# Semaphore waits for evacuating the adaLN modulation columns from PSUM bank 7 on the Vector engine

A Trainium2 kernel in raw Bass, reviewed for correctness before it was run.

## The reference

~~~python
import numpy as np
import jax
import jax.numpy as jnp
from jax import lax
D_MODEL = 1024
BATCH = 1
SEQ = 1024
DEPTH = 1
BRANCH_WIDTH = D_MODEL // 2
N_BRANCH = 3
FOX_HEAD_DIM = 64
FOX_HEADS = BRANCH_WIDTH // FOX_HEAD_DIM
FOX_BLOCK = 128
FOX_FORGET_BIAS = 2.0
ML_HEADS = 4
ML_DV = BRANCH_WIDTH // ML_HEADS
ML_DQK = ML_DV // 2
ML_CONV = 4
ML_CHUNK = 128
HG_HEADS = 4
HG_DV = BRANCH_WIDTH // HG_HEADS
HG_DK = 128
HG_CHUNK = 64
N_EXPERTS = 64
N_GROUPS = 8
TOPK_GROUPS = 4
TOP_K = 8
D_FF_EXPERT = D_MODEL // 4
D_FF_SHARED = D_MODEL // 4
ROUTE_SCALE = 2.5
MOE_BLOCK = 256
EPS = 1e-6
IN_SPLITS = (
    FOX_HEADS * FOX_HEAD_DIM, FOX_HEADS * FOX_HEAD_DIM, FOX_HEADS * FOX_HEAD_DIM, FOX_HEADS,
    2 * ML_HEADS * ML_DQK, ML_HEADS * ML_DV, ML_HEADS, ML_HEADS, ML_HEADS * ML_DV,
    HG_HEADS * HG_DK, HG_HEADS * HG_DK, HG_HEADS * HG_DV, HG_HEADS * HG_DV,
    N_BRANCH * D_MODEL,
)
D_IN = 3 * FOX_HEADS * FOX_HEAD_DIM + FOX_HEADS + 2 * ML_HEADS * ML_DQK + 2 * ML_HEADS * ML_DV + 2 * ML_HEADS + 2 * HG_HEADS * HG_DK + 2 * HG_HEADS * HG_DV + N_BRANCH * D_MODEL
kernel_name = "hybrid_fox_mlstm_hgrn2_moe_adaln"
def _rms(x):
    xf = x.astype(jnp.float32)
    return xf * lax.rsqrt(jnp.mean(xf * xf, axis=-1, keepdims=True) + EPS)
def _heads(a, n_heads):
    b, s, _ = a.shape
    return a.reshape(b, s, n_heads, -1).transpose(0, 2, 1, 3)
def _merge_heads(a):
    b, h, s, d = a.shape
    return a.transpose(0, 2, 1, 3).reshape(b, s, h * d)
def _to_chunks(a, chunk):
    b, h, s = a.shape[:3]
    return jnp.moveaxis(a.reshape(b, h, s // chunk, chunk, *a.shape[3:]), 2, 0)
def _from_chunks(a):
    nc, b, h, chunk = a.shape[:4]
    return jnp.moveaxis(a, 0, 2).reshape(b, h, nc * chunk, *a.shape[4:])
def _causal_depthwise_conv(x, w):
    width, ch = w.shape
    return lax.conv_general_dilated(
        x, w.astype(x.dtype)[:, None, :], window_strides=(1,), padding=[(width - 1, 0)],
        dimension_numbers=("NWC", "WIO", "NWC"), feature_group_count=ch)
def _forgetting_attention(q, k, v, logf):
    b, h, s, dh = q.shape
    cum = jnp.cumsum(logf, axis=-1)
    k_pos = jnp.arange(s)
    scale = dh ** -0.5
    def block(i):
        start = i * FOX_BLOCK
        qb = lax.dynamic_slice_in_dim(q, start, FOX_BLOCK, axis=2)
        fq = lax.dynamic_slice_in_dim(cum, start, FOX_BLOCK, axis=2)
        logits = jnp.einsum("bhtd,bhsd->bhts", qb, k).astype(jnp.float32) * scale
        logits = logits + fq[..., :, None] - cum[..., None, :]
        q_pos = start + jnp.arange(FOX_BLOCK)
        logits = jnp.where(k_pos[None, :] <= q_pos[:, None], logits, -jnp.inf)
        p = jax.nn.softmax(logits, axis=-1)
        return jnp.einsum("bhts,bhsd->bhtd", p.astype(v.dtype), v)
    out = lax.map(block, jnp.arange(s // FOX_BLOCK))
    return jnp.moveaxis(out, 0, 2).reshape(b, h, s, dh)
def _mlstm_chunkwise(q, k, v, i_pre, logf):
    b, h, s, dqk = q.shape
    dv = v.shape[-1]
    causal = jnp.tril(jnp.ones((ML_CHUNK, ML_CHUNK), dtype=bool))
    xs = tuple(_to_chunks(a, ML_CHUNK) for a in (q, k, v, i_pre, logf))
    def step(carry, xs_c):
        c_mat, n_vec, m_prev = carry
        qb, kb, vb, ib, fb = xs_c
        bcum = jnp.cumsum(fb, axis=-1)
        log_d = bcum[..., :, None] - bcum[..., None, :] + ib[..., None, :]
        log_d = jnp.where(causal, log_d, -jnp.inf)
        log_inter = bcum + m_prev[..., None]
        m_t = jnp.maximum(jnp.max(log_d, axis=-1), log_inter)
        w_intra = jnp.exp(log_d - m_t[..., None])
        w_inter = jnp.exp(log_inter - m_t)
        sc = jnp.einsum("bhtd,bhsd->bhts", qb, kb) * w_intra
        num = jnp.einsum("bhts,bhsv->bhtv", sc, vb) + w_inter[..., None] * jnp.einsum("bhtd,bhdv->bhtv", qb, c_mat)
        den = jnp.sum(sc, axis=-1) + w_inter * jnp.einsum("bhtd,bhd->bht", qb, n_vec)
        h_out = num / jnp.maximum(jnp.abs(den), jnp.exp(-m_t))[..., None]
        b_last = bcum[..., -1]
        log_w_in = b_last[..., None] - bcum + ib
        m_new = jnp.maximum(b_last + m_prev, jnp.max(log_w_in, axis=-1))
        w_in = jnp.exp(log_w_in - m_new[..., None])
        decay = jnp.exp(b_last + m_prev - m_new)
        c_mat = decay[..., None, None] * c_mat + jnp.einsum("bhs,bhsd,bhsv->bhdv", w_in, kb, vb)
        n_vec = decay[..., None] * n_vec + jnp.einsum("bhs,bhsd->bhd", w_in, kb)
        return (c_mat, n_vec, m_new), h_out
    init = (jnp.zeros((b, h, dqk, dv), jnp.float32), jnp.zeros((b, h, dqk), jnp.float32), jnp.zeros((b, h), jnp.float32))
    _, hs = lax.scan(step, init, xs)
    return _from_chunks(hs)
def _hgrn2_chunkwise(q, k, v, logf):
    b, h, s, dk = q.shape
    dv = v.shape[-1]
    causal = jnp.tril(jnp.ones((HG_CHUNK, HG_CHUNK), dtype=bool))
    xs = tuple(_to_chunks(a, HG_CHUNK) for a in (q, k, v, logf))
    def step(state, xs_c):
        qb, kb, vb, gb = xs_c
        a = jnp.cumsum(gb, axis=2)
        rel = a[:, :, :, None, :] - a[:, :, None, :, :]
        decay = jnp.exp(jnp.where(causal[:, :, None], rel, -jnp.inf))
        sc = jnp.einsum("bhtd,bhsd,bhtsd->bhts", qb, kb, decay)
        out = jnp.einsum("bhts,bhsv->bhtv", sc, vb) + jnp.einsum("bhtd,bhdv->bhtv", qb * jnp.exp(a), state)
        a_last = a[:, :, -1]
        state = jnp.exp(a_last)[..., None] * state + jnp.einsum("bhsd,bhsv->bhdv", kb * jnp.exp(a_last[:, :, None] - a), vb)
        return state, out
    _, outs = lax.scan(step, jnp.zeros((b, h, dk, dv), jnp.float32), xs)
    return _from_chunks(outs)
def _hybrid_mixer(h, w_in, fox_bf, fox_q_g, fox_k_g, mlstm_conv, mlstm_bi, mlstm_bf, mlstm_norm_g,
                  hgrn_lb, hgrn_norm_g, w_branch, w_out):
    dt = h.dtype
    b, s, _ = h.shape
    proj = h @ w_in
    split_idx = np.cumsum(IN_SPLITS)[:-1].tolist()
    (fq, fk, fv, ff, mqk, mv, mi, mf, mo, hf, hq, hi, hg, gates) = jnp.split(proj, split_idx, axis=-1)
    qh = (_rms(_heads(fq, FOX_HEADS)) * fox_q_g).astype(dt)
    kh = (_rms(_heads(fk, FOX_HEADS)) * fox_k_g).astype(dt)
    logf_fox = jax.nn.log_sigmoid(ff.astype(jnp.float32) + fox_bf).transpose(0, 2, 1)
    y_fox = _merge_heads(_forgetting_attention(qh, kh, _heads(fv, FOX_HEADS), logf_fox))
    qk = jax.nn.silu(_causal_depthwise_conv(mqk, mlstm_conv))
    mq, mk = jnp.split(qk, 2, axis=-1)
    i_pre = (mi.astype(jnp.float32) + mlstm_bi).transpose(0, 2, 1)
    logf_ml = jax.nn.log_sigmoid(mf.astype(jnp.float32) + mlstm_bf).transpose(0, 2, 1)
    hm = _mlstm_chunkwise(_heads(mq, ML_HEADS), _heads(mk, ML_HEADS) * (ML_DQK ** -0.5), _heads(mv, ML_HEADS), i_pre, logf_ml)
    y_ml = (jax.nn.sigmoid(mo.astype(jnp.float32)) * _merge_heads(_rms(hm)) * mlstm_norm_g).astype(dt)
    fz = _heads(hf, HG_HEADS).astype(jnp.float32)
    lb = hgrn_lb.reshape(HG_HEADS, HG_DK)[None, :, None, :]
    logf_hg = jnp.logaddexp(jnp.log(lb), jnp.log1p(-lb) + jax.nn.log_sigmoid(fz))
    k_hg = (1.0 - lb) * jax.nn.sigmoid(-fz)
    q_hg = jax.nn.silu(_heads(hq, HG_HEADS))
    oh = _hgrn2_chunkwise(q_hg, k_hg, _heads(hi, HG_HEADS), logf_hg)
    y_hg = (_merge_heads(_rms(oh)) * hgrn_norm_g * jax.nn.silu(hg.astype(jnp.float32))).astype(dt)
    g = jax.nn.sigmoid(gates).reshape(b, s, N_BRANCH, D_MODEL)
    merged = g[:, :, 0] * (y_fox @ w_branch[0]) + g[:, :, 1] * (y_ml @ w_branch[1]) + g[:, :, 2] * (y_hg @ w_branch[2])
    return merged @ w_out
def _moe_ffn(h, router_w, router_bias, w1, w3, w2, ws1, ws3, ws2):
    t, d = h.shape
    scores = jax.nn.sigmoid((h @ router_w).astype(jnp.float32))
    choice = scores + router_bias
    grp_score = lax.top_k(choice.reshape(t, N_GROUPS, N_EXPERTS // N_GROUPS), 2)[0].sum(-1)
    _, grp_idx = lax.top_k(grp_score, TOPK_GROUPS)
    grp_mask = jnp.any(grp_idx[:, :, None] == jnp.arange(N_GROUPS)[None, None, :], axis=1)
    masked = jnp.where(jnp.repeat(grp_mask, N_EXPERTS // N_GROUPS, axis=1), choice, -jnp.inf)
    _, idx = lax.top_k(masked, TOP_K)
    wts = jnp.take_along_axis(scores, idx, axis=-1)
    wts = wts / jnp.sum(wts, axis=-1, keepdims=True) * ROUTE_SCALE
    n_assign = t * TOP_K
    flat_e = idx.reshape(n_assign)
    order = jnp.argsort(flat_e)
    sorted_e = flat_e[order]
    tok = (order // TOP_K).astype(jnp.int32)
    counts = jax.ops.segment_sum(jnp.ones((n_assign,), jnp.int32), flat_e, num_segments=N_EXPERTS)
    padded = (counts + MOE_BLOCK - 1) // MOE_BLOCK * MOE_BLOCK
    pad_end = jnp.cumsum(padded)
    pad_start = pad_end - padded
    start = jnp.cumsum(counts) - counts
    dest = pad_start[sorted_e] + jnp.arange(n_assign) - start[sorted_e]
    n_blocks = -(-n_assign // MOE_BLOCK) + N_EXPERTS
    n_rows = n_blocks * MOE_BLOCK
    row_tok = jnp.full((n_rows,), t, jnp.int32).at[dest].set(tok)
    row_w = jnp.zeros((n_rows,), jnp.float32).at[dest].set(wts.reshape(n_assign)[order])
    blk_exp = jnp.minimum(jnp.searchsorted(pad_end, jnp.arange(n_blocks) * MOE_BLOCK, side="right"), N_EXPERTS - 1)
    h_pad = jnp.concatenate([h, jnp.zeros((1, d), h.dtype)], axis=0)
    def body(y, xs_b):
        rt, rw, e = xs_b
        xb = h_pad[rt]
        hid = jax.nn.silu(xb @ w1[e]) * (xb @ w3[e])
        ob = (hid @ w2[e]) * rw[:, None]
        return y.at[rt].add(ob.astype(y.dtype)), None
    y, _ = lax.scan(body, jnp.zeros((t + 1, d), h.dtype),
                    (row_tok.reshape(n_blocks, MOE_BLOCK), row_w.reshape(n_blocks, MOE_BLOCK), blk_exp))
    shared = (jax.nn.silu(h @ ws1) * (h @ ws3)) @ ws2
    return y[:t] + shared
def setup_inputs(seed: int = 0) -> dict:
    key = jax.random.key(seed)
    ks = jax.random.split(key, 32)
    f32 = jnp.float32
    D = D_MODEL
    def nrm(k, shape, scale):
        return jax.random.normal(k, shape, f32) * scale
    return {
        "x": nrm(ks[0], (BATCH, SEQ, D), 1.0),
        "c": nrm(ks[1], (BATCH, D), 1.0),
        "ada_w": nrm(ks[2], (DEPTH, D, 6 * D), 0.5 * D ** -0.5),
        "ada_b": nrm(ks[3], (DEPTH, 6 * D), 0.02),
        "norm1_g": 1.0 + nrm(ks[4], (DEPTH, D), 0.05),
        "norm2_g": 1.0 + nrm(ks[5], (DEPTH, D), 0.05),
        "w_in": nrm(ks[6], (DEPTH, D, D_IN), D ** -0.5),
        "fox_bf": FOX_FORGET_BIAS + nrm(ks[7], (DEPTH, FOX_HEADS), 0.5),
        "fox_q_g": 1.0 + nrm(ks[8], (DEPTH, FOX_HEAD_DIM), 0.05),
        "fox_k_g": 1.0 + nrm(ks[9], (DEPTH, FOX_HEAD_DIM), 0.05),
        "mlstm_conv": nrm(ks[10], (DEPTH, ML_CONV, 2 * ML_HEADS * ML_DQK), ML_CONV ** -0.5),
        "mlstm_bi": nrm(ks[11], (DEPTH, ML_HEADS), 0.1),
        "mlstm_bf": jnp.linspace(3.0, 6.0, ML_HEADS, dtype=f32)[None, :] + nrm(ks[12], (DEPTH, ML_HEADS), 0.1),
        "mlstm_norm_g": 1.0 + nrm(ks[13], (DEPTH, ML_HEADS * ML_DV), 0.05),
        "hgrn_lower_bounds": nrm(ks[14], (DEPTH, HG_HEADS * HG_DK), 0.1),
        "hgrn_norm_g": 1.0 + nrm(ks[15], (DEPTH, HG_HEADS * HG_DV), 0.05),
        "w_branch": nrm(ks[16], (DEPTH, N_BRANCH, BRANCH_WIDTH, D), BRANCH_WIDTH ** -0.5),
        "w_out": nrm(ks[17], (DEPTH, D, D), D ** -0.5),
        "router_w": nrm(ks[18], (DEPTH, D, N_EXPERTS), D ** -0.5),
        "router_bias": nrm(ks[19], (DEPTH, N_EXPERTS), 0.01),
        "exp_w1": nrm(ks[20], (DEPTH, N_EXPERTS, D, D_FF_EXPERT), D ** -0.5),
        "exp_w3": nrm(ks[21], (DEPTH, N_EXPERTS, D, D_FF_EXPERT), D ** -0.5),
        "exp_w2": nrm(ks[22], (DEPTH, N_EXPERTS, D_FF_EXPERT, D), D_FF_EXPERT ** -0.5),
        "sh_w1": nrm(ks[23], (DEPTH, D, D_FF_SHARED), D ** -0.5),
        "sh_w3": nrm(ks[24], (DEPTH, D, D_FF_SHARED), D ** -0.5),
        "sh_w2": nrm(ks[25], (DEPTH, D_FF_SHARED, D), D_FF_SHARED ** -0.5),
    }
def reference(x, c, ada_w, ada_b, norm1_g, norm2_g, w_in, fox_bf, fox_q_g, fox_k_g, mlstm_conv, mlstm_bi,
              mlstm_bf, mlstm_norm_g, hgrn_lower_bounds, hgrn_norm_g, w_branch, w_out, router_w, router_bias,
              exp_w1, exp_w3, exp_w2, sh_w1, sh_w3, sh_w2):
    b, s, d = x.shape
    dt = x.dtype
    cond = jax.nn.silu(c)
    lb_all = jnp.cumsum(jax.nn.softmax(hgrn_lower_bounds.astype(jnp.float32), axis=0), axis=0)
    lb_all = lb_all - lb_all[0]
    for l in range(DEPTH):
        mod = (cond @ ada_w[l] + ada_b[l])[:, None, :]
        sh1, sc1, g1, sh2, sc2, g2 = jnp.split(mod, 6, axis=-1)
        h = (_rms(x) * norm1_g[l] * (1.0 + sc1) + sh1).astype(dt)
        mixed = _hybrid_mixer(h, w_in[l], fox_bf[l], fox_q_g[l], fox_k_g[l], mlstm_conv[l], mlstm_bi[l],
                              mlstm_bf[l], mlstm_norm_g[l], lb_all[l], hgrn_norm_g[l], w_branch[l], w_out[l])
        x = x + g1 * mixed
        h = (_rms(x) * norm2_g[l] * (1.0 + sc2) + sh2).astype(dt)
        y = _moe_ffn(h.reshape(b * s, d), router_w[l], router_bias[l], exp_w1[l], exp_w3[l], exp_w2[l],
                     sh_w1[l], sh_w3[l], sh_w2[l]).reshape(b, s, d)
        x = x + g2 * y
    return x
_drawn_inputs = setup_inputs
def setup_inputs(seed=0):
    import zlib
    import numpy as np
    out = dict(_drawn_inputs(seed))
    spreads = {}
    factors = {'fox_q_g': 5.725,
     'fox_k_g': 4.974,
     'mlstm_bi': 8.0,
     'mlstm_norm_g': 4.455,
     'hgrn_norm_g': 3.579}
    for name, (base, spread) in spreads.items():
        noise = np.random.default_rng([zlib.crc32(name.encode()), seed]).standard_normal(out[name].shape)
        drawn = base * np.exp(spread * noise) if base else spread * noise
        out[name] = jnp.asarray(drawn.astype(out[name].dtype))
    for name, factor in factors.items():
        out[name] = (out[name] * factor).astype(out[name].dtype)
    return out
~~~

## The kernel before

This version failed with a data race:

~~~text
PsumBankConflict: PSUM bank conflict (core 0): DVE READ(psum) and the earlier PE WRITE(psum) both use PSUM bank 7, partitions 0-31, and nothing orders them: the earlier instruction is PE instruction #113 and engine DVE is only synchronized with PE instructions through #109. Two engines may not access one 2048-byte PSUM bank within the same 32-partition quadrant at the same time, reads included and whether or not their bytes overlap (here partitions 0-127 on PE and 0-127 on DVE): the bank is one single-ported RAM per partition and the hardware does not arbitrate. On trn2 the NEFF runs to completion and NRT reports TRAINIUM_NC_ERROR_TYPE_PSUM_COLLISION (NRT_EXEC_COMPLETED_WITH_ERR, code 1004), a colliding read can return corrupted data and a colliding Activation or DVE write is mostly dropped; measured for every pairing of a PE write, an Activation read or write and a DVE read or write in one block, clean across quadrants and across banks. Order the two with a semaphore wait, or put them on different banks. (neuron-cc's scheduler fences such pairs, in a pass concourse does not run; Tile serializes the accesses to each PSUM bank.)
Prior Instruction I-2281 :  PE Matmult out=[dt.float32@psum_set+3599:[[4096, 128], [1, 1]]] in=[dt.float32@ones_set:[[128, 128], [1, 1]], dt.float32@mem_set+48000:[[48128, 128], [1, 128]]] start_tensor_calc=True stop_tensor_calc=True tile_size=(128, 128) tile_position=(0, 0)  update:S[s_mod]++1
[cut]
~~~

Parts that the change does not touch are left out, as marked.

~~~python
from contextlib import ExitStack
import concourse.bass as bass
from concourse import mybir
F32 = mybir.dt.float32
I32 = mybir.dt.int32
U32 = mybir.dt.uint32
BF16 = mybir.dt.bfloat16
ALU = mybir.AluOpType
ACT = mybir.ActivationFunctionType
AX = mybir.AxisListType
P = 128
BW = 512
EPS = 1e-6
NEG = -1.0e30
FAR = 2048
HALF = 64
WIDE = 256
def layer_kernel(nc, a, out):
    T, D = a["x"].shape[1:]
    NT, KD = T // P, D // P
    FH, FD = a["fox_bf"].shape[1], a["fox_q_g"].shape[1]
    MH = a["mlstm_bi"].shape[1]
    W = FH * FD
    MV = W // MH
    MQ = MV // 2
    HH = W // P
    TAPS = a["mlstm_conv"].shape[1]
    NE = a["router_w"].shape[2]
    NG, TOPG, TOPK, ROUTE = 8, 4, 8, 2.5
    GE = NE // NG
    FF = a["exp_w1"].shape[3]
    FK = FF // P
# ... lines 33 to 40 left out
    with ctx:
        sb = lambda name, shape, dt=F32: ctx.enter_context(nc.sbuf_tensor(name, shape, dt))
        sem = lambda name: ctx.enter_context(nc.semaphore(name))
        dram = lambda name, shape: nc.dram_tensor(name, shape, F32, kind="Internal").ap()
# ... lines 45 to 51 left out
        psum = ctx.enter_context(nc.psum_tensor("psum", [P, 8, BW], F32))
        bank = lambda b: psum[:, b, :]
        banks = lambda b, n, **kw: psum[:, b:b + n, :].rearrange("p b n -> p (b n)")
        HT_N, RING_N = KD * T, 3 * 8 * BW
# ... lines 56 to 93 left out
        R = [view(12288 + 1024 * j, T) for j in range(10)]
# ... lines 95 to 145 left out
        NI = NE + NE // 2
# ... lines 147 to 159 left out
        UP_N, DOWN_N = 2 * KD * FF, FK * D
        DOWN_AT = 4 * UP_N
# ... lines 162 to 178 left out
        NV = NI + 8 - NE
        past, over, items = view(12000, NV)[0:NE, :], view(12040, 4)[0:NE, :], view(12048, 3, NV)[0:NE]
        TBLOCKS = ["fv", "fq", "fk", "mqk", "mv", "mo", "hf", "hq", "hi", "hg"]
        NADA, NLATE = 4, 4 * D // (BW // 2)
# ... lines 183 to 186 left out
        NDMA = {"sh0": 2}
        ADA = (0, 2, 1, 3)
        TRANSPOSED = {3, 6, 7} | set(range(10, 16))
        NU, U_B = 8 * 16, 24
        FSTEPS = FH // 2 * NT
        FOX_FIRST, FOX_FILL = 2, ((1, 1), (1, 1, 1))
        CONV_FILL = [2, 2, 2, 1]
        ML_FILL, ML_LAST = [1, 2, 1], 3
        HG_FILL = [8, 1, 1, 1, 1, 1, 1, 1, 0, 1, 1, 3]
        FOX_HALVES = FOX_FIRST + FSTEPS // 2 * sum(sum(f) for f in FOX_FILL)
# ... lines 197 to 201 left out
        U_C = U_B + 2 + FOX_HALVES // 2
# ... lines 203 to 211 left out
        R_MQK, R_MV, R_MO, R_HF, R_HQ, R_HI, R_HG, R_G = (8 * j for j in range(8))
        early = ExitStack()
        whole, sem = sem, lambda name: early.enter_context(nc.semaphore(name))
# ... lines 215 to 220 left out
        s_ada, s_part = whole("s_ada"), sem("s_part")
        s_mod, s_modc, s_a1 = sem("s_mod"), sem("s_modc"), sem("s_a1")
        s_ss, s_w0, s_dg, s_xt, s_xea, s_xed, s_hA, s_hD = (
            sem(n) for n in ("s_ss", "s_w0", "s_dg", "s_xt", "s_xea", "s_xed", "s_hA", "s_hD"))
# ... lines 225 to 313 left out
        RMS_ONE = -2.0 ** 13
# ... lines 315 to 695 left out
        def _(pe):
# ... lines 697 to 708 left out
            def ada_columns(j):
# ... lines 710 to 712 left out
                for c in range(4):
                    mm = t.matmul(psum[:, 7, 4 * ADA[j] + c:4 * ADA[j] + c + 1], part[j % 2][:, c * P:(c + 1) * P], ones[:, 0:1],
                                  start=True, stop=True)
                mm.then_inc(s_mod, 1)
            def late_columns(b):
                pe.wait_ge(s_late, b + 1)
                for c in range(2):
                    mm = t.matmul(psum[:, 7, 256 + 2 * b + c:257 + 2 * b + c], late[b % 2][:, c * P:(c + 1) * P], ones[:, 0:1],
                                  start=True, stop=True)
                mm.then_inc(s_mod, 1)
            def project_half(u, z):
                q, v = divmod(u, 8)
# ... lines 725 to 1292 left out
        def _(act):
# ... lines 1294 to 1315 left out
            for j in range(4):
                act.wait_ge(s_adm, j + 1)
                if j >= 2:
                    act.wait_ge(s_mod, j - 1)
                s.activation(part[j % 2], bank(4 + j % 2), ACT.Copy).then_inc(s_part, 1)
                if j < 2:
# ... lines 1322 to 1383 left out
            def fox_turned(n, z, hd):
                N = min(4, fox_place(n)[1] + 1 - 4 * z)
# ... lines 1386 to 1423 left out
                act.wait_ge(m_w, c + 1)
                s.activation(mw, mw, ACT.Exp).then_inc(m_e, 1)
            def ml_inter(c):
                act.wait_ge(m_B, c + 1)
                if c >= 1:
                    act.wait_ge(m_y, c)
                for h in range(MH):
                    o = (h // 2) * (MV + 1)
                    ins = s.activation(mnum[:, h, :], psum[:, (4, 7)[h % 2], o:o + MV + 1], ACT.Copy, scale=mcol[:, 1, c, h:h + 1])
                ins.then_inc(m_in, 1)
            def ml_turned(c):
                act.wait_ge(m_yt, c + 1)
                s.activation(yTm[:, :, c * P:(c + 1) * P], bank(5).rearrange("p (j n) -> p j n", j=4), ACT.Copy).then_inc(m_yc, 1)
            for c in range(NT):
                ml_exp(c)
                fill(ML_FILL[0] + ML_FILL[1])
                if c >= 1:
                    ml_turned(c - 1)
                fill(ML_FILL[2])
                ml_inter(c)
            def head_gate(h):
                z = hln[h]
                link(s.activation(z, hz, ACT.Abs))
                link(s.activation(z, z, ACT.Exp, scale=-1.0))
                s.activation(z, z, ACT.Ln, bias=1.0).then_inc(h_ab, 1)
            act.wait_ge(m_y, 2)
            act.wait_ge(h_zq, 32)
            head_gate(0)
            fill(ML_LAST)
            link(s.activation(hq, hq, ACT.Silu))
            ml_turned(NT - 1)
            for h in range(HH):
                if h == 0:
                    act.wait_ge(h_vg, 32)
                    link(s.activation(hg, hg, ACT.Silu))
                else:
                    act.wait_ge(h_zq, 32 * (h + 1))
                    act.wait_ge(h_vg, 32 * (h + 1))
                    s.activation(hq, hq, ACT.Silu)
                    link(s.activation(hg, hg, ACT.Silu))
                    head_gate(h)
                fill(HG_FILL[0] // 2)
                act.wait_ge(h_lf, h + 1)
                s.activation(hk, hk, ACT.Exp).then_inc(h_k, 1)
                act.wait_ge(h_a, h + 1)
                s.activation(hqe, ha, ACT.Exp).then_inc(h_ea, 1)
                act.wait_ge(h_d, h + 1)
                s.activation(hkd, hkd, ACT.Exp).then_inc(h_de, 1)
                for step in range(12):
                    if step < 7:
                        act.wait_ge(h_x, 7 * h + step + 1)
                        s.activation(hE[step % 2], hE[step % 2], ACT.Exp).then_inc(h_e, 1)
                    fill(HG_FILL[step] - (HG_FILL[0] // 2 if step == 0 else 0))
                    if step == 8:
                        act.wait_ge(h_kt, h + 1)
                        s.activation(hkT, psum[:, 4:6, :].rearrange("p b n -> p (b n)"), ACT.Copy).then_inc(h_kc, 1)
                act.wait_ge(h_yt, h + 1)
                s.activation(yTh[:, h, :], psum[:, 6:8, :].rearrange("p b n -> p (b n)"), ACT.Copy).then_inc(h_yc, 1)
            for n in range(48):
                act.wait_ge(s_g[n % 3], 16 * (n // 3 + 1))
                s.activation(gt[n % 3], gt[n % 3], ACT.Sigmoid).then_inc(s_gs, 1)
            up_bank = lambda i: (0, 1, 2)[i - 5] if i >= 5 else 2
            def squares(i):
                act.wait_ge(s_x2, i + 1)
                if i >= 1:
                    act.wait_ge(s_sq, i)
                s.activation(h2[i % 2], x2[i % 5], ACT.Square, accum_out=stat[:, 32 + i:33 + i]).then_inc(s_sq, 1)
            def rows_copy(i):
                act.wait_ge(s_h2t, i + 1)
                s.activation(h2T[:, :, i * P:(i + 1) * P], psum[:, 4:6, :].rearrange("p b (k n) -> p (b k) n", k=4), ACT.Copy).then_inc(s_h2c, 1)
            def scores(i):
                act.wait_ge(s_rt, i + 1)
                if i >= 1:
                    act.wait_ge(s_sel, i)
                s.activation(sco, psum[:, 6, 0:NE], ACT.Sigmoid).then_inc(s_sg, 1)
            def shared_silu(i):
                act.wait_ge(s_H, i + 1)
                if i >= 1:
                    act.wait_ge(s_hd, i)
                s.activation(sgm, bank(up_bank(i))[:, 0:FF], ACT.Silu).then_inc(s_si, 1)
            def shared_copy(i):
                act.wait_ge(s_ht, i + 1)
                if i >= 1:
                    act.wait_ge(s_sO, i)
                s.activation(shT.rearrange("p k n -> p (k n)"), psum[:, 3, 0:FF], ACT.Copy).then_inc(s_hc, 1)
            for i in range(NT):
                if i >= 4:
                    shared_copy(i - 4)
                if i >= 1:
                    rows_copy(i - 1)
                squares(i)
                if i >= 1:
                    scores(i - 1)
                if i >= 3:
                    shared_silu(i - 3)
            rows_copy(7)
            scores(7)
            shared_silu(5)
            shared_copy(4)
            shared_copy(5)
            shared_silu(6)
            shared_silu(7)
            shared_copy(6)
            shared_copy(7)
            def rows_turned(j, half):
                s.activation(xgT[:, 4 * half:4 * half + 4, P * j:P * (j + 1)], bank(2 * j + half).rearrange("p (k n) -> p k n", n=P),
                             ACT.Copy).then_inc((e_xTa, e_xTb)[half][j], 1)
            def silu(j):
                s.activation(sg[:, j, :], bank(4 + j)[:, 0:FF], ACT.Silu).then_inc(e_si[j], 1)
            def hidden_turned(j, p, n):
                s.activation(hidT[p][:, :, P * j:P * j + n], psum[:, 5, FF * j:FF * j + 2 * n].rearrange("p (f n) -> p f n", f=FK), ACT.Copy).then_inc(e_hc[j], 1)
            act.wait_ge(s_ya, NT - 1)
            act.wait_ge(s_tab, 1)
            act.wait_ge(e_clear, 1)
            for x in (*e_xTa, *e_xTb, *e_si, *e_hc):
                act.sem_inc(x, 1)
            second, wide = Count(act, "second"), Count(act, "wide")
            def copy_second():
                second.up()
                second.wait(e_Ta[1])
                rows_turned(1, 0)
                second.wait(e_Tb[1])
                rows_turned(1, 1)
            def copy_first(now):
                act.wait_ge(e_Ta[0], now)
                rows_turned(0, 0)
                act.wait_ge(e_Tb[0], now)
                rows_turned(0, 1)
            with act.If(tokens(act, 0) > P):
                copy_second()
            act.nop()
            copy_first(1)
            def act_item(it, q):
                i = 4 * it + q
                n, n_next = tokens(act, i), tokens(act, i + 1)
                now = act.snap(i + 2)
                act.wait_ge(e_H[0], now)
                silu(0)
                with act.If(n > P):
                    wide.up()
                    wide.wait(e_H[1])
                    silu(1)
                act.nop()
                with act.If(n_next > P):
                    copy_second()
                act.nop()
                with act.If(n_next > 0):
                    copy_first(now)
                act.nop()
                with act.If(n > HALF):
                    with act.If(n > P):
                        wide.wait(e_hT[1])
                        hidden_turned(0, q % 2, P)
                        with act.If(n > P + HALF):
                            hidden_turned(1, q % 2, P)
                        with act.Else():
                            hidden_turned(1, q % 2, HALF)
                        act.nop()
                    with act.Else():
                        act.wait_ge(e_hT[0], now)
                        hidden_turned(0, q % 2, P)
                    act.nop()
                with act.Else():
                    act.wait_ge(e_hT[0], now)
                    hidden_turned(0, q % 2, HALF)
                act.nop()
            with act.Fori(0, NI // 4) as it:
                with act.If(tokens(act, 4 * it) > 0):
                    for q in range(4):
                        with act.If(tokens(act, 4 * it + q) > 0):
                            act_item(it, q)
                        act.nop()
                act.nop()
        @block.vector
        def _(dve):
            v = nc.vector
            link = Chain(dve, s_dve)
            dve.wait_ge(s_iota, 3)
            v.tensor_copy(col_i[:, :], tI)
            v.tensor_copy(tok[:, :], tokI)
            v.tensor_scalar(dump[:, :], sI[:, 0:1], float(T), None, ALU.add)
            link(v.tensor_tensor(xI, sI, tI, ALU.bitwise_xor))
            dve.wait_ge(s_pconst, 4)
            for l in range(7):
                if l == 1:
                    dve.wait_ge(s_vt, 1)
                    v.tensor_copy(vcol[:, :], psum[:, 6, 0:88]).then_inc(s_vc, 1)
                link(v.tensor_scalar(shI, xI, l, None, ALU.logical_shift_right))
                link(v.tensor_scalar(eqf, shI, 1.0, None, ALU.is_equal))
                link(v.tensor_tensor(levels[:, l, :], eqf, upper[:, :], ALU.mult))
            v.tensor_copy(levels[:, 7, :], ident[:, :]).then_inc(s_dconst, 1)
            def diagonals(half):
                dve.wait_ge(s_ss, 4 * half + 4)
                rms_scale(link, stat[:, 4 * half:4 * half + 4], D, stat[:, 8 + 4 * half:12 + 4 * half])
                for i in range(4 * half, 4 * half + 4):
                    v.tensor_scalar(rdiag[:, i, :], ident[:, :], stat[:, 8 + i:9 + i], None, ALU.mult).then_inc(s_dg, 1)
            dve.wait_ge(s_vc, 1)
            diagonals(0)
            def mod_columns(j):
                dve.wait_ge(s_mod, (1, 2, 4, 4)[j])
            def mod_columns(j):
                dve.wait_ge(s_mod, j + 1)
                c = 4 * ADA[j]
                v.tensor_tensor(mod[:, c:c + 4], psum[:, 7, c:c + 4], vcol[:, c:c + 4], ALU.add).then_inc(s_modc, 1)
            def scale_columns(lo):
                v.scalar_tensor_tensor(out=a1[:, lo:lo + 4], in0=mod[:, 8 + lo:12 + lo], scalar=1.0, in1=vcol[:, 48 + lo:52 + lo],
                                       op0=ALU.add, op1=ALU.mult).then_inc(s_a1, 1)
            def scale_x(k, half):
                x = hT[:, k, half * BW:(half + 1) * BW]
                return v.tensor_scalar(x, x, a1[:, k:k + 1], mod[:, k:k + 1], ALU.mult, ALU.add)
            def late_sums(b):
                dve.wait_ge(s_ada, 16 * (b + 1))
                if b >= 2:
                    dve.wait_ge(s_mod, NADA + b - 1)
                y = late[b % 2]
                c = lambda k: vcol[:, 64 + k:65 + k]
                link(v.tensor_scalar(y, adax[:, 0, :], c(0), None, ALU.mult))
                for k in range(1, KD):
                    ins = v.scalar_tensor_tensor(out=y, in0=adax[:, k, :], scalar=c(k), in1=y, op0=ALU.mult, op1=ALU.add)
                    if k < KD - 1:
                        link(ins)
                ins.then_inc(s_late, 1)
            for i in range(NT):
                dve.wait_ge(s_xt, i + 1)
                v.tensor_copy(hT[:, 4:8, i * P:(i + 1) * P], bank(2 * (i % 2) + 1).rearrange("p (k n) -> p k n", k=4)).then_inc(s_xed, 1)
                if i == 3:
                    diagonals(1)
                if i in (5, 7):
                    mod_columns((i - 5) // 2)
            dve.wait_ge(s_modc, 2)
            scale_columns(0)
            dve.wait_ge(s_a1, 1)
            dve.wait_ge(s_xea, NT)
            for half in range(2):
                for k in range(3):
                    ins = scale_x(k, half)
                ins.then_inc(s_hD, 1)
            mod_columns(2)
            mod_columns(3)
            dve.wait_ge(s_modc, 4)
            scale_columns(4)
            dve.wait_ge(s_a1, 2)
            for half in range(2):
                for k in range(4, 7):
                    ins = scale_x(k, half)
                ins.then_inc(s_hD, 1)
            dve.wait_ge(s_cond, 1)
            v.tensor_copy(vcol[:, 64:72].unsqueeze(2), condp[:, :, 0:1]).then_inc(s_vc, 1)
            dve.wait_ge(s_nd, 16 * 7)
            link(v.tensor_scalar(gq[:, :], gq[:, :], FD ** -0.5, None, ALU.mult))
            dve.wait_ge(s_rows, 1)
            wide = lambda c0, n: psum[c0:c0 + n, 4:6, :].rearrange("p b n -> p (b n)")
            r = lambda j, n=MH: R[j][0:n, :]
            for j, c0, n in ((0, 0, FH), (3, 32, MH), (4, 64, MH)):
                v.tensor_scalar(r(j, n), wide(c0, n), bias[c0:c0 + n, :], None, ALU.add).then_inc(s_zr, 1)
            dve.wait_ge(s_zr, 3)
            link(v.tensor_copy(r(7), r(3)))
            dve.sem_inc(s_lr, 2)
            def log_gate(j, l, o, n):
                link(v.scalar_tensor_tensor(out=r(o, n), in0=r(j, n), scalar=0.0, in1=r(l, n), op0=ALU.min, op1=ALU.subtract))
            dve.wait_ge(s_er, 1)
            log_gate(0, 1, 0, FH)
            link(v.memset(r(8, FH), 1.0))
            link(v.tensor_tensor_scan(out=r(2, FH), data0=r(8, FH), data1=r(0, FH), initial=0.0, op0=ALU.mult, op1=ALU.add))
            v.tensor_scalar(r(2, FH), r(2, FH), -1.0, None, ALU.mult).then_inc(s_fr, 1)
            dve.wait_ge(s_er, 2)
            log_gate(4, 3, 4, MH)
            link(v.tensor_tensor_scan(out=r(3), data0=r(8), data1=r(4), initial=0.0, op0=ALU.mult, op1=ALU.add))
            link(v.tensor_tensor(r(5), r(7), r(3), ALU.subtract))
            link(v.tensor_tensor_scan(out=r(4), data0=r(5), data1=r(5), initial=0.0, op0=ALU.max, op1=ALU.max))
            link(v.tensor_tensor(r(8), r(3), r(4), ALU.add))
            M3 = r(4).rearrange("p (c t) -> p c t", t=P)
            E0 = R[0][0:MH, 0:NT]
            E1 = R[0][0:MH, NT:2 * NT]
            link(v.memset(R[0][0:MH, 0:1], 0.0))
            link(v.tensor_copy(R[0][0:MH, 1:NT], M3[:, 0:NT - 1, P - 1:P].rearrange("p c o -> p (c o)")))
            link(v.tensor_copy(E1, M3[:, :, P - 1:P].rearrange("p c o -> p (c o)")))
            spread = lambda x: x.unsqueeze(2).to_broadcast([MH, NT, P])
            c3 = lambda x: x.rearrange("p (c t) -> p c t", t=P)
            link(v.tensor_tensor(c3(r(6)), spread(E0), M3, ALU.subtract))
            link(v.tensor_tensor(c3(r(9)), c3(r(5)), spread(E1), ALU.subtract))
            link(v.tensor_tensor(R[1][0:MH, 0:NT], E0, E1, ALU.subtract))
            link(v.tensor_scalar(r(7), r(4), -1.0, None, ALU.mult))
            dve.sem_inc(s_mr, 2)
            def normalise(u):
                gain = (gq, gk)[u // 8]
                x, y = raw[u % 2], qn[u % 2]
                x3, y3 = (z.rearrange("p (h d) -> p h d", d=FD) for z in (x, y))
                dve.wait_ge(s_ev, u + 9)
                if u >= 2:
                    dve.wait_ge(s_qt, u - 1)
                link(v.tensor_tensor(sqb, x, x, ALU.mult))
                link(v.tensor_reduce(stat[:, 24:24 + FH], sqb.rearrange("p (h d) -> p h d", d=FD), AX.X, ALU.add))
                rms_scale(link, stat[:, 24:24 + FH], FD, stat[:, 24:24 + FH])
                link(v.tensor_tensor(y3, x3, stat[:, 24:24 + FH].unsqueeze(2).to_broadcast([P, FH, FD]), ALU.mult))
                v.tensor_tensor(y3, y3, gain[:, :].unsqueeze(1).to_broadcast([P, FH, FD]), ALU.mult).then_inc(s_qn, 1)
            for u in range(16):
                normalise(u)
            def fox_max(n, hd):
                j, i = fox_place(n)
                nb, p, c = ncb[(j + 1) % 2][hd], pl[n % 2][hd], 2 * (n % 2) + hd
                if i == NT - 1:
                    dve.wait_ge(s_nc[j % 2], 32 * (j // 2 + 1))
                last = nb[:, i * P:(i + 1) * P]
                link(v.tensor_tensor(last, last, foxmask[:, :], ALU.add))
                if n >= 2:
                    dve.wait_ge(s_T, 2 * fox_count[n - 1])
                m = lambda z: stat[:, 40 + 2 * hd + z:41 + 2 * hd + z]
                for z in range(fox_chunks(n)):
                    q, c0 = fox_count[n] + z, BW * z
                    c1 = min(c0 + BW, P * (i + 1))
                    dve.wait_ge(s_S, q + 1)
                    ins = v.tensor_tensor_reduce(p[:, c0:c1], psum[:, 2 + 2 * (q % 2) + hd, 0:c1 - c0], nb[:, c0:c1], 1.0, -3.0e38,
                                                 ALU.add, ALU.max, m(z))
                link(ins)
                v.tensor_scalar(stat[:, 16 + c:17 + c], m(0), m(fox_chunks(n) - 1), -1.0, ALU.max, ALU.mult).then_inc(s_pl, 1)
            def fox_normalise(n, hd):
                N, c = P * (fox_place(n)[1] + 1), 2 * (n % 2) + hd
                dve.wait_ge(s_fe, 2 * n + hd + 1)
                link(v.reciprocal(stat[:, 44 + hd:45 + hd], stat[:, 20 + c:21 + c]))
                x = pl[n % 2][hd][:, 0:N]
                v.tensor_scalar(x, x, stat[:, 44 + hd:45 + hd], None, ALU.mult).then_inc(s_p, 1)
            dve.wait_ge(s_vc, 2)
            for n in range(FSTEPS):
                for hd in range(2):
                    fox_max(n, hd)
                for hd in range(2):
                    fox_normalise(n, hd)
                if n % 2 == 1:
                    late_sums(n // 2)
            dve.wait_ge(s_mod, NADA + NLATE)
            v.tensor_tensor(mod[:, 16:48], psum[:, 7, 256:288], vcol[:, 16:48], ALU.add).then_inc(s_modc, 1)
            dve.wait_ge(s_modc, NADA + 1)
            dve.wait_ge(s_y, FSTEPS)
            link(v.scalar_tensor_tensor(out=mod[:, 32:40], in0=mod[:, 32:40], scalar=1.0, in1=vcol[:, 56:64], op0=ALU.add, op1=ALU.mult))
            v.tensor_scalar(mod[:, 32:40], mod[:, 32:40], 1.0 / RMS_ONE, None, ALU.mult).then_inc(s_modc, 1)
            dve.wait_ge(s_pad, 2)
            for j in range(4):
                dve.wait_ge(s_cin[j % 2], 16 * (j // 2 + 1))
                tap = lambda w: vcol[:, 72 + 4 * w + j:73 + 4 * w + j]
                x, y = conv_in[j % 2], mqkT[:, j, :]
                link(v.tensor_scalar(y, x[:, 0:T], tap(0), None, ALU.mult))
                for w in range(1, TAPS):
                    ins = v.scalar_tensor_tensor(out=y, in0=x[:, w:w + T], scalar=tap(w), in1=y, op0=ALU.mult, op1=ALU.add)
                    if w < TAPS - 1:
                        link(ins)
                ins.then_inc(s_cv, 1)
            dve.wait_ge(s_rd, 64)
            b3 = lambda x: x.unsqueeze(2).to_broadcast([P, MH, P])
            M1 = MV + 1
            def ml_weights(c):
                dve.wait_ge(s_nm[c % 2], 16 * (c // 2 + 1))
                link(v.tensor_tensor(mw, nmb[c % 2], b3(mcol[:, 0, c, :]), ALU.add))
                v.tensor_scalar(mw, mw, 0.0, None, ALU.min).then_inc(m_w, 1)
            ml_weights(0)
            for c in range(NT):
                dve.wait_ge(m_ST, c + 1)
                kt = psum[:, 3, 0:MH * MQ].rearrange("p (h d) -> p h d", d=MQ)
                v.tensor_tensor(mkw, kt, mcol[:, 3, c, :].unsqueeze(2).to_broadcast([P, MH, MQ]), ALU.mult).then_inc(m_kw, 1)
                dve.wait_ge(m_k, c + 1)
                for b in range(2):
                    ins = v.tensor_tensor(msc[:, b::2, :], psum[:, (4, 7)[b], 0:2 * P].rearrange("p (j n) -> p j n", j=2), mw[:, b::2, :], ALU.mult)
                ins.then_inc(m_sc, 1)
                if c + 1 < NT:
                    dve.wait_ge(m_sc, c + 1)
                    ml_weights(c + 1)
                dve.wait_ge(m_B, c + 1)
                if c == 0:
                    dve.wait_ge(s_pad, 4)
                for h in range(MH):
                    b, j = MQ * (h % 2), h // 2
                    ins = v.scalar_tensor_tensor(out=mC[b:b + MQ, j, :], in0=mC[b:b + MQ, j, :], scalar=mdec[b:b + MQ, h, c:c + 1],
                                                 in1=psum[b:b + MQ, 3, j * M1:(j + 1) * M1], op0=ALU.mult, op1=ALU.add)
                ins.then_inc(m_st, 1)
                dve.wait_ge(m_in, c + 1)
                for j in range(2):
                    ins = v.tensor_tensor(mnum[:, 2 * j:2 * j + 2, :], mnum[:, 2 * j:2 * j + 2, :],
                                          psum[:, 5 + j, 0:2 * M1].rearrange("p (h n) -> p h n", h=2), ALU.add)
                ins.then_inc(m_num, 1)
                dve.wait_ge(m_num, c + 1)
                den = stat[:, 44:44 + MH]
                dsum = mnum[:, :, MV:M1]
                link(v.scalar_tensor_tensor(out=den.unsqueeze(2), in0=dsum, scalar=-1.0, in1=dsum, op0=ALU.mult, op1=ALU.max))
                link(v.tensor_tensor(den, den, mcol[:, 2, c, :], ALU.max))
                link(v.reciprocal(den, den))
                if c >= 1:
                    dve.wait_ge(m_yt, c)
                else:
                    dve.wait_ge(s_mos, 1)
                m3, y3 = mtmp.rearrange("p (h n) -> p h n", h=MH), my.rearrange("p (h n) -> p h n", h=MH)
                link(v.tensor_tensor(m3, mnum[:, :, 0:MV], b3(den), ALU.mult))
                link(v.tensor_tensor(my, mtmp, mtmp, ALU.mult))
                ss = stat[:, 48:48 + MH]
                link(v.tensor_reduce(ss, y3, AX.X, ALU.add))
                rms_scale(link, ss, MV, ss)
                link(v.tensor_tensor(m3, m3, b3(ss), ALU.mult))
                link(v.tensor_tensor(mtmp, mtmp, gml[:, :], ALU.mult))
                v.tensor_tensor(my, mtmp, mo[:, c, :], ALU.mult).then_inc(m_y, 1)
            c8 = lambda x: x.rearrange("p (c t) -> p c t", t=P)
            for h in range(HH):
                dve.wait_ge(h_ab, h + 1)
                link(v.scalar_tensor_tensor(out=hqe, in0=hz, scalar=0.0, in1=hln[h], op0=ALU.min, op1=ALU.subtract))
# ... lines 1826 to 2179 left out
_INS = ["x", "c", "ada_w", "ada_b", "norm1_g", "norm2_g", "w_in", "fox_bf", "fox_q_g", "fox_k_g", "mlstm_conv",
        "mlstm_bi", "mlstm_bf", "mlstm_norm_g", "hgrn_lower_bounds", "hgrn_norm_g", "w_branch", "w_out", "router_w",
        "router_bias", "exp_w1", "exp_w3", "exp_w2", "sh_w1", "sh_w3", "sh_w2"]
def kernel(**inputs):
# ... lines 2184 to 2189 left out
    for name in _INS:
        v = _np.ascontiguousarray(inputs[name])
        arrays[f"in_{name}"] = v
        args[name] = nc.dram_tensor(f"in_{name}", v.shape, _mybir.dt.from_np(v.dtype), kind="ExternalInput").ap()
    out = nc.dram_tensor("out_x", arrays["in_x"].shape, F32, kind="ExternalOutput").ap()
# ... lines 2195 to 2198 left out
~~~

## The change

The first sixteen modulation columns (shift and scale of the first norm) are built by TensorE in four groups, all in PSUM bank 7, and VectorE adds the bias to each group as it moves it to SBUF. TensorE issues the last two groups with no handshake between them, so VectorE should wait for both before it reads either. The change leaves one `mod_columns`, whose wait table `(1, 2, 4, 4)` says this, and drops the older definition that waited for `j + 1`.

~~~diff
--- before.py
+++ after.py
@@ -1620,10 +1620,8 @@
             dve.wait_ge(s_vc, 1)
             diagonals(0)
             def mod_columns(j):
                 dve.wait_ge(s_mod, (1, 2, 4, 4)[j])
-            def mod_columns(j):
-                dve.wait_ge(s_mod, j + 1)
                 c = 4 * ADA[j]
                 v.tensor_tensor(mod[:, c:c + 4], psum[:, 7, c:c + 4], vcol[:, c:c + 4], ALU.add).then_inc(s_modc, 1)
             def scale_columns(lo):
                 v.scalar_tensor_tensor(out=a1[:, lo:lo + 4], in0=mod[:, 8 + lo:12 + lo], scalar=1.0, in1=vcol[:, 48 + lo:52 + lo],
~~~

## The check

The check is the build for the chip, then a run in the instruction-level simulator with its race detector on. The run must end, and the outputs must be finite and agree with the reference within bounds. The ways it can end:

A. it passes
B. a data race: two accesses to the same memory (SBUF, PSUM or DRAM) that nothing orders, a PSUM bank conflict among them
C. a semaphore race: a wait that different increments can meet, or an increment or clear that is not ordered with a wait and can change what the wait sees
D. deadlock or hang: instructions wait on each other for ever, whether the build finds the cycle, the simulator stops, or the run times out
E. NaN or inf turns up in an output or on the way
F. wrong values: finite, but they differ from the reference by more than the check allows
G. a read of memory that was never written or still holds another tile's data, or an access out of bounds
H. the build refuses the kernel: no space, an operand or instruction that the hardware rules do not allow, or a check of the builder such as low-precision accumulation
I. the chip stops the program with an error

## The review, before the run

**What the old report says.** The PE write is at `psum+3599`. 3599 = 7·512 + 15, so it is bank 7, column 15. In `ada_columns` the column is `4 * ADA[j] + c`, and with `ADA = (0, 2, 1, 3)` column 15 is j = 3, c = 3. That is the last matmul of the fourth group, the one carrying `update:S[s_mod]++`. DVE was synchronized through PE #109, four matmuls earlier, which fits the last matmul of group 2. The read was therefore `mod_columns(2)` after `s_mod >= 3`. Python kept the second `def mod_columns(j)`, so the first one with the table was dead code.

**After the change.** A single definition remains: wait, `c = 4 * ADA[j]`, add, `then_inc(s_modc, 1)`. The body is complete and `c` is still defined. For j = 2 the wait is 4, met only by the increment on #113. PE matmuls complete in order, so all of #110–#113 are ordered before the read. For j = 3 the wait is 4, as before. The Trainium skill's PSUM page forbids two engines in one bank and quadrant even at disjoint columns, so waiting for both groups is the right kind of remedy.

**j = 0 and j = 1.** Their waits are 1 and 2 in both versions, so execution is unchanged up to `mod_columns(2)`. A race of these reads with groups 1 or 2 would have been met earlier in the old run. The PE lines that order them are not shown, so this rests on that run.

**Deadlock.** `mod_columns(2)` now needs group 3. ACT's `part` copy for j = 3 waits for `s_adm` 4 and `s_mod` 2, neither of which needs `mod_columns(2)`. The old report calls #113 the *earlier* access, so PE reached it without `s_modc` 3. No cycle is seen.

**Counts.**
- `s_mod`: four groups give 4. `NLATE` = 4·1024/256 = 16 late groups bring it to 20, the value of the final wait `NADA + NLATE`.
- FSTEPS = 32, and `late_sums` runs on odd n, which gives 16 calls.
- `late_sums(b)` for b ≥ 2 waits for 4 + b − 1, which is the increment of late group b − 2. This protects `late[b % 2]`.
- `s_modc`: 2 before `scale_columns(0)`, 4 before `scale_columns(4)`, then 5. The 2 and the 4 fit one increment per `mod_columns` call; the fifth is the increment on the add into `mod[:, 16:48]`.

**Bank 7 afterwards.** `late_columns` waits for `s_late`, which DVE raises after it has waited for `s_modc` 4, so these writes follow all four reads. The late read of columns 256:288 follows `s_mod` 20. The mLSTM reads of bank 7 come later in DVE order.

**Values.** j = 0, 1 fill `mod[:, 0:4]` and `mod[:, 8:12]`, which is what `scale_columns(0)` and `scale_x` for k = 0..2 use. j = 2, 3 fill 4:8 and 12:16 for the second half. The bias slice of `vcol` uses the same columns, and `s_vc` is waited for first. Each column matmul is its own `start=True, stop=True` group, so a cleared written-bit loses no partial sum.

**SBUF.** `mod` and `a1` are written and read on DVE with `s_modc` and `s_a1` waits between. `hT` columns from ACT are guarded by `s_xea`.

**Least trusted place.** The PE program between #113 and the first `late_columns` is not shown. If an early projection over the first four k-blocks used bank 7, it could meet `mod_columns(2)` or `(3)`. The old run also stopped very early, so it says nothing about the thousands of later instructions in this arrangement. The change itself touches none of them.

A 0.73, B 0.11, C 0.03, D 0.04, E 0.01, F 0.05, G 0.01, H 0.01, I 0.01.

Forecast: A

## The result

The version passed the check. It also gave the right result on a Trainium2 chip.

## Why

**The failing pair, counted out.** The old report puts the PE write at `psum+3599`. That is 7·512 + 15, so bank 7, column 15. With `4 * ADA[j] + c` and `ADA = (0, 2, 1, 3)`, column 15 belongs to j = 3, c = 3, the last matmul of the fourth group. It carries `update:S[s_mod]++`.

DVE was synchronized only through PE #109, four PE instructions before #113. If the four matmuls of a group are consecutive on PE, #109 ends the third group. DVE had then waited for `s_mod` 3, as `mod_columns(2)` did under `dve.wait_ge(s_mod, j + 1)`. The DVE instruction itself is cut from the report, so the call is inferred from these numbers.

**Why disjoint columns did not help.** `mod_columns(2)` reads columns 4:8, while the fourth group writes 12:16. The report states the rule per bank and 32-partition quadrant, whether or not the bytes overlap.

**What orders them now.** Python keeps the last `def` of a name, so the table `(1, 2, 4, 4)` was dead in the old version. With one definition left, j = 2 waits for 4. In the lines shown, the value 4 can come only from the fourth ADA group. The fifth increment belongs to `late_columns(0)`, which first does `pe.wait_ge(s_late, b + 1)`. In the lines shown, DVE raises `s_late` only in `late_sums`, after both remaining `mod_columns` calls in its program. The wait therefore puts the read after every matmul of the fourth group.

The two versions differ only in this function, and for j = 0, 1 and 3 the waits are equal. The old version raced and the new one passed, so the wait for j = 2 decides the outcome.

**Why the longer wait does not hang.** The old report calls #113 the earlier access, so PE reached it before the third read. For j = 3, ACT waits for `s_mod` to reach j - 1 = 2 before it fills `part[1]` again, and that value comes from the first two groups. Had PE waited for `s_modc` 3 before the fourth group, PE would have stood before the matmuls that raise `s_mod` to 4. DVE would have stood before the read that raises `s_modc` to 3. That form was not run.

**Bank 7 afterwards.** `dve.wait_ge(s_modc, 4)` precedes every `late_sums`, so the late matmuls follow all four reads. The final read of columns 256:288 waits for `NADA + NLATE` = 4 + 16 = 20, the four ADA groups and all sixteen late ones.

**Slips that would have broken it.** Keeping the wait at 3 for j = 2 is the old version, which was run and raced. Deleting the second definition's wait but leaving its `def` line in place would have left the read with no `s_mod` wait at all; this was not run.

**Not settled.** The PE lines that keep later groups away from the reads for j = 0 and j = 1 are among the lines left out. The pass shows that no conflict was found there, not which line orders them. The same holds for the rest of the kernel, which the old run did not reach.

## On a chip

Here the chip run was also made and gave the right result, but one clean chip run is weaker evidence of order than the race detector. The Trainium skill's PSUM page says that colliding reads near the edge of the overlap window can be wrong even without the error being raised. How often the old version would have collided on a chip was not run.

## The review in hindsight

The forecast was right. The deciding step was the decoding of `psum+3599` as bank 7, column 15, followed by "The read was therefore `mod_columns(2)` after `s_mod >= 3`" and the remark that the table was dead code under the second `def`. From there the wait of 4 closes the reported pair.

The deadlock question was closed with evidence as well: "PE reached it without `s_modc` 3".

One gap is small but real. The review says the wait is "met only by the increment on #113" and does not show there that a late increment cannot supply it. The lines for that, the `s_late` wait in `late_columns` and the place of `late_sums` in DVE order, appear only further down for another purpose. The place it trusted least, the PE program between the fourth group and the first late group, held.

## What to carry to other kernels

When a name is defined twice in one scope with no call between, read the last definition as the one that runs, and check whether a corrected wait sits in the dead one. When a producer issues several groups into the same quadrants of one PSUM bank with no handshake between them, a consumer's wait for the group whose columns it reads does not keep that read apart from the groups still to come, because the rule is per bank and quadrant. Check that the wait covers the last group issued, and that any later write to that bank waits for the read. After lengthening a wait, check that nothing the producer needs depends on the read behind that wait.
